# On-chip memory layout: pool order, an offset for the normalised-activation tile, and shared tags for small work tiles

A Trainium2 kernel in Tile, reviewed for correctness before it was run.

## The reference

~~~python
import math
import jax
import jax.numpy as jnp
from jax import lax
import numpy as np
D_MODEL = 1024
BATCH = 1
SEQ = 256
DEPTH = 4
N_MIXERS = 3
N_GDN = (DEPTH + 2) // 3
N_SB = (DEPTH + 1) // 3
N_DSA = DEPTH // 3
D_FF = 2816
NORM_EPS = 1e-6
ROPE_THETA = 500000.0
Q_BLOCK = 128
GDN_HEADS = 8
GDN_HEAD_DIM = 128
GDN_DIM = GDN_HEADS * GDN_HEAD_DIM
GDN_CONV = 4
GDN_CHUNK = 64
GDN_IN = 4 * GDN_DIM + 2 * GDN_HEADS
SB_HEADS = 8
SB_HEAD_DIM = 128
SB_DIM = SB_HEADS * SB_HEAD_DIM
DSA_HEADS = 8
DSA_Q_RANK = 384
DSA_KV_RANK = 256
DSA_ROPE_DIM = 32
DSA_NOPE_DIM = 96
DSA_QK_DIM = DSA_ROPE_DIM + DSA_NOPE_DIM
DSA_V_DIM = 128
DSA_IDX_HEADS = 8
DSA_IDX_DIM = 64
DSA_TOPK_MAX = 256
DSA_IN = DSA_Q_RANK + DSA_KV_RANK + DSA_ROPE_DIM + DSA_IDX_DIM + DSA_IDX_HEADS
kernel_name = 'hybrid_gdn_stickbreak_dsa_macaron'
def rmsnorm(x, g):
    xf = x.astype(jnp.float32)
    y = xf * lax.rsqrt(jnp.mean(xf * xf, axis=-1, keepdims=True) + NORM_EPS)
    return (y * g.astype(jnp.float32)).astype(x.dtype)
def l2norm(x):
    return x * lax.rsqrt(jnp.sum(x * x, axis=-1, keepdims=True) + NORM_EPS)
def rope(x, pos):
    r = x.shape[-1]
    half = r // 2
    inv_freq = ROPE_THETA ** (-jnp.arange(half, dtype=jnp.float32) * (2.0 / r))
    ang = pos.astype(jnp.float32)[:, None] * inv_freq[None, :]
    shape = (pos.shape[0],) + (1,) * (x.ndim - 3) + (half,)
    cos = jnp.cos(ang).reshape(shape)
    sin = jnp.sin(ang).reshape(shape)
    xf = x.astype(jnp.float32)
    x1, x2 = xf[..., :half], xf[..., half:]
    return jnp.concatenate([x1 * cos - x2 * sin, x2 * cos + x1 * sin], axis=-1).astype(x.dtype)
def partial_rope(x, pos):
    r = x.shape[-1] // 4
    return jnp.concatenate([rope(x[..., :r], pos), x[..., r:]], axis=-1)
def swiglu(h, w_gu, w_down):
    gate, up = jnp.split(h @ w_gu, 2, axis=-1)
    return (jax.nn.silu(gate) * up) @ w_down
def causal_depthwise_conv(x, w):
    kw, ch = w.shape
    return lax.conv_general_dilated(
        x, w[:, None, :].astype(x.dtype), window_strides=(1,), padding=[(kw - 1, 0)],
        dimension_numbers=('NWC', 'WIO', 'NWC'), feature_group_count=ch)
def to_blocks(t, block):
    b, s = t.shape[:2]
    return jnp.swapaxes(t.reshape((b, s // block, block) + t.shape[2:]), 0, 1)
def from_blocks(t):
    nb, b, blk = t.shape[:3]
    return jnp.swapaxes(t, 0, 1).reshape((b, nb * blk) + t.shape[3:])
def chunk_gated_delta_rule(q, k, v, g, beta):
    bsz, seq, nh, dk = q.shape
    dv = v.shape[-1]
    c = GDN_CHUNK
    n = seq // c
    def chunks(t):
        return jnp.moveaxis(t.reshape((bsz, n, c, nh) + t.shape[3:]), 3, 1)
    q, k, v, g, beta = chunks(q), chunks(k), chunks(v), chunks(g), chunks(beta)
    g_cum = jnp.cumsum(g, axis=-1)
    incl = jnp.tril(jnp.ones((c, c), dtype=bool))
    strict = jnp.tril(jnp.ones((c, c), dtype=bool), -1)
    seg = g_cum[..., :, None] - g_cum[..., None, :]
    decay = jnp.where(incl, jnp.exp(jnp.where(incl, seg, 0.0)), 0.0)
    kk = jnp.einsum('bhnid,bhnjd->bhnij', k, k)
    lower = jnp.where(strict, beta[..., :, None] * kk * decay, 0.0)
    eye = jnp.eye(c, dtype=jnp.float32)
    rhs = jnp.concatenate([v * beta[..., None], k * (beta * jnp.exp(g_cum))[..., None]], axis=-1)
    sol = lax.linalg.triangular_solve(lower + eye, rhs, left_side=True, lower=True, unit_diagonal=True)
    u_in, w = sol[..., :dv], sol[..., dv:]
    qk = jnp.einsum('bhnid,bhnjd->bhnij', q, k) * decay
    q_dec = q * jnp.exp(g_cum)[..., None]
    k_dec = k * jnp.exp(g_cum[..., -1:] - g_cum)[..., None]
    g_tot = jnp.exp(g_cum[..., -1])
    xs = tuple(jnp.moveaxis(t, 2, 0) for t in (u_in, w, qk, q_dec, k_dec, g_tot))
    def step(state, inp):
        u_c, w_c, qk_c, qd_c, kd_c, gt_c = inp
        u = u_c - jnp.einsum('bhck,bhkv->bhcv', w_c, state)
        o = jnp.einsum('bhck,bhkv->bhcv', qd_c, state) + jnp.einsum('bhcj,bhjv->bhcv', qk_c, u)
        state = state * gt_c[..., None, None] + jnp.einsum('bhck,bhcv->bhkv', kd_c, u)
        return state, o
    state0 = jnp.zeros((bsz, nh, dk, dv), jnp.float32)
    _, o = lax.scan(step, state0, xs)
    return jnp.transpose(o, (1, 0, 3, 2, 4)).reshape(bsz, seq, nh, dv)
def gated_deltanet(h, w_in, conv_w, a_log, dt_bias, norm_g, w_out):
    bsz, seq, _ = h.shape
    proj = h @ w_in
    qkv = jax.nn.silu(causal_depthwise_conv(proj[..., :3 * GDN_DIM], conv_w))
    z = proj[..., 3 * GDN_DIM:4 * GDN_DIM]
    b_logit = proj[..., 4 * GDN_DIM:4 * GDN_DIM + GDN_HEADS].astype(jnp.float32)
    a = proj[..., 4 * GDN_DIM + GDN_HEADS:].astype(jnp.float32)
    def heads(t):
        return t.reshape(bsz, seq, GDN_HEADS, GDN_HEAD_DIM).astype(jnp.float32)
    q, k, v = (heads(t) for t in jnp.split(qkv, 3, axis=-1))
    q = l2norm(q) * GDN_HEAD_DIM ** -0.5
    k = l2norm(k)
    beta = jax.nn.sigmoid(b_logit)
    g = -jnp.exp(a_log.astype(jnp.float32)) * jax.nn.softplus(a + dt_bias.astype(jnp.float32))
    o = chunk_gated_delta_rule(q, k, v, g, beta)
    o = rmsnorm(o, norm_g) * jax.nn.silu(heads(z))
    return o.reshape(bsz, seq, GDN_DIM).astype(h.dtype) @ w_out
def stick_breaking_attention(h, w_in, w_out):
    bsz, seq, _ = h.shape
    q, k, v = (t.reshape(bsz, seq, SB_HEADS, SB_HEAD_DIM).astype(jnp.float32)
               for t in jnp.split(h @ w_in, 3, axis=-1))
    scale = SB_HEAD_DIM ** -0.5
    key_pos = jnp.arange(seq)
    def block(args):
        q_blk, t0 = args
        z = jnp.einsum('bqhd,bkhd->bhqk', q_blk, k) * scale
        q_pos = t0 + jnp.arange(Q_BLOCK)
        earlier = key_pos[None, :] < q_pos[:, None]
        log_beta = jax.nn.log_sigmoid(z)
        log_fail = jnp.where(earlier, log_beta - z, 0.0)
        log_a = log_beta + lax.cumsum(log_fail, axis=3, reverse=True) - log_fail
        att = jnp.where(earlier, jnp.exp(log_a), 0.0)
        return jnp.einsum('bhqk,bkhd->bqhd', att, v)
    starts = jnp.arange(seq // Q_BLOCK, dtype=jnp.int32) * Q_BLOCK
    o = from_blocks(lax.map(block, (to_blocks(q, Q_BLOCK), starts)))
    return o.reshape(bsz, seq, SB_DIM).astype(h.dtype) @ w_out
def dsa_sparse_attention(h, w_in, cq_g, ckv_g, kidx_g, w_uq, w_qidx, w_uk, w_uv, w_out):
    bsz, seq, _ = h.shape
    topk = min(DSA_TOPK_MAX, seq // 4)
    pos = jnp.arange(seq)
    proj = h @ w_in
    o1 = DSA_Q_RANK
    o2 = o1 + DSA_KV_RANK
    o3 = o2 + DSA_ROPE_DIM
    o4 = o3 + DSA_IDX_DIM
    c_q = rmsnorm(proj[..., :o1], cq_g)
    c_kv = rmsnorm(proj[..., o1:o2], ckv_g)
    k_rope = rope(proj[..., o2:o3], pos)
    k_idx = partial_rope(rmsnorm(proj[..., o3:o4], kidx_g), pos).astype(jnp.float32)
    w_idx = proj[..., o4:].astype(jnp.float32) * (DSA_IDX_HEADS ** -0.5 * DSA_IDX_DIM ** -0.5)
    q = (c_q @ w_uq).reshape(bsz, seq, DSA_HEADS, DSA_QK_DIM)
    q_rope = rope(q[..., :DSA_ROPE_DIM], pos)
    q_nope = q[..., DSA_ROPE_DIM:]
    q_idx = partial_rope((c_q @ w_qidx).reshape(bsz, seq, DSA_IDX_HEADS, DSA_IDX_DIM), pos)
    q_abs = jnp.einsum('bshn,chn->bshc', q_nope, w_uk.reshape(DSA_KV_RANK, DSA_HEADS, DSA_NOPE_DIM))
    q_lat = jnp.concatenate([q_abs, q_rope], axis=-1).astype(jnp.float32)
    k_lat = jnp.concatenate([c_kv, k_rope], axis=-1).astype(jnp.float32)
    scale = DSA_QK_DIM ** -0.5
    batch_ix = jnp.arange(bsz)[:, None, None]
    def block(args):
        qi, wi, ql, t0 = args
        q_pos = t0 + jnp.arange(Q_BLOCK)
        logits = jnp.einsum('bqhd,bkd->bqhk', qi, k_idx)
        score = jnp.einsum('bqh,bqhk->bqk', wi, jax.nn.relu(logits))
        score = jnp.where(pos[None, None, :] <= q_pos[None, :, None], score, -jnp.inf)
        _, idx = lax.top_k(score, topk)
        sel = k_lat[batch_ix, idx]
        att = jnp.einsum('bqhr,bqkr->bqhk', ql, sel) * scale
        att = jnp.where((idx <= q_pos[None, :, None])[:, :, None, :], att, -jnp.inf)
        p = jax.nn.softmax(att, axis=-1)
        return jnp.einsum('bqhk,bqkc->bqhc', p, sel[..., :DSA_KV_RANK])
    starts = jnp.arange(seq // Q_BLOCK, dtype=jnp.int32) * Q_BLOCK
    o_lat = from_blocks(lax.map(block, (to_blocks(q_idx.astype(jnp.float32), Q_BLOCK),
                                        to_blocks(w_idx, Q_BLOCK),
                                        to_blocks(q_lat, Q_BLOCK), starts)))
    o = jnp.einsum('bshc,chv->bshv', o_lat,
                   w_uv.reshape(DSA_KV_RANK, DSA_HEADS, DSA_V_DIM).astype(jnp.float32))
    return o.reshape(bsz, seq, DSA_HEADS * DSA_V_DIM).astype(h.dtype) @ w_out
def setup_inputs(seed: int = 0) -> dict:
    key = jax.random.key(seed)
    ks = jax.random.split(key, 26)
    f32 = jnp.float32
    def dense(k, shape):
        return jax.random.normal(k, shape, f32) * shape[-2] ** -0.5
    def gain(k, shape):
        return 1.0 + 0.02 * jax.random.normal(k, shape, f32)
    x = jax.random.normal(ks[0], (BATCH, SEQ, D_MODEL), f32)
    dt = jnp.exp(jax.random.uniform(ks[12], (N_GDN, GDN_HEADS), f32, math.log(1e-3), math.log(1e-1)))
    return {
        'x': x,
        'ffn1_norm': gain(ks[1], (DEPTH, D_MODEL)),
        'ffn1_w_gu': dense(ks[2], (DEPTH, D_MODEL, 2 * D_FF)),
        'ffn1_w_down': dense(ks[3], (DEPTH, D_FF, D_MODEL)),
        'mix_norm': gain(ks[4], (DEPTH, D_MODEL)),
        'ffn2_norm': gain(ks[5], (DEPTH, D_MODEL)),
        'ffn2_w_gu': dense(ks[6], (DEPTH, D_MODEL, 2 * D_FF)),
        'ffn2_w_down': dense(ks[7], (DEPTH, D_FF, D_MODEL)),
        'gdn_w_in': dense(ks[8], (N_GDN, D_MODEL, GDN_IN)),
        'gdn_conv': jax.random.normal(ks[10], (N_GDN, GDN_CONV, 3 * GDN_DIM), f32) * GDN_CONV ** -0.5,
        'gdn_a_log': jnp.log(jax.random.uniform(ks[11], (N_GDN, GDN_HEADS), f32, 1.0, 16.0)),
        'gdn_dt_bias': dt + jnp.log(-jnp.expm1(-dt)),
        'gdn_norm': gain(ks[13], (N_GDN, GDN_HEAD_DIM)),
        'gdn_w_out': dense(ks[9], (N_GDN, GDN_DIM, D_MODEL)),
        'sb_w_in': dense(ks[14], (N_SB, D_MODEL, 3 * SB_DIM)),
        'sb_w_out': dense(ks[15], (N_SB, SB_DIM, D_MODEL)),
        'dsa_w_in': dense(ks[16], (N_DSA, D_MODEL, DSA_IN)),
        'dsa_cq_norm': gain(ks[17], (N_DSA, DSA_Q_RANK)),
        'dsa_ckv_norm': gain(ks[18], (N_DSA, DSA_KV_RANK)),
        'dsa_kidx_norm': gain(ks[19], (N_DSA, DSA_IDX_DIM)),
        'dsa_w_uq': dense(ks[20], (N_DSA, DSA_Q_RANK, DSA_HEADS * DSA_QK_DIM)),
        'dsa_w_qidx': dense(ks[21], (N_DSA, DSA_Q_RANK, DSA_IDX_HEADS * DSA_IDX_DIM)),
        'dsa_w_uk': dense(ks[22], (N_DSA, DSA_KV_RANK, DSA_HEADS * DSA_NOPE_DIM)),
        'dsa_w_uv': dense(ks[23], (N_DSA, DSA_KV_RANK, DSA_HEADS * DSA_V_DIM)),
        'dsa_w_out': dense(ks[24], (N_DSA, DSA_HEADS * DSA_V_DIM, D_MODEL)),
        'final_norm': gain(ks[25], (D_MODEL,)),
    }
def reference(x, ffn1_norm, ffn1_w_gu, ffn1_w_down, mix_norm, ffn2_norm, ffn2_w_gu, ffn2_w_down,
              gdn_w_in, gdn_conv, gdn_a_log, gdn_dt_bias, gdn_norm, gdn_w_out,
              sb_w_in, sb_w_out,
              dsa_w_in, dsa_cq_norm, dsa_ckv_norm, dsa_kidx_norm, dsa_w_uq, dsa_w_qidx,
              dsa_w_uk, dsa_w_uv, dsa_w_out, final_norm):
    for i in range(DEPTH):
        kind, j = i % N_MIXERS, i // N_MIXERS
        x = x + 0.5 * swiglu(rmsnorm(x, ffn1_norm[i]), ffn1_w_gu[i], ffn1_w_down[i])
        h = rmsnorm(x, mix_norm[i])
        if kind == 0:
            m = gated_deltanet(h, gdn_w_in[j], gdn_conv[j], gdn_a_log[j], gdn_dt_bias[j],
                               gdn_norm[j], gdn_w_out[j])
        elif kind == 1:
            m = stick_breaking_attention(h, sb_w_in[j], sb_w_out[j])
        else:
            m = dsa_sparse_attention(h, dsa_w_in[j], dsa_cq_norm[j], dsa_ckv_norm[j],
                                     dsa_kidx_norm[j], dsa_w_uq[j], dsa_w_qidx[j],
                                     dsa_w_uk[j], dsa_w_uv[j], dsa_w_out[j])
        x = x + m.astype(x.dtype)
        x = x + 0.5 * swiglu(rmsnorm(x, ffn2_norm[i]), ffn2_w_gu[i], ffn2_w_down[i])
    return rmsnorm(x, final_norm)
_drawn_inputs = setup_inputs
def setup_inputs(seed=0):
    import zlib
    import numpy as np
    out = dict(_drawn_inputs(seed))
    spreads = {}
    factors = {'ffn2_norm': 2.726,
     'dsa_cq_norm': 3.508,
     'dsa_ckv_norm': 8.0,
     'dsa_kidx_norm': 3.599,
     'final_norm': 2.795}
    for name, (base, spread) in spreads.items():
        noise = np.random.default_rng([zlib.crc32(name.encode()), seed]).standard_normal(out[name].shape)
        drawn = base * np.exp(spread * noise) if base else spread * noise
        out[name] = jnp.asarray(drawn.astype(out[name].dtype))
    for name, factor in factors.items():
        out[name] = (out[name] * factor).astype(out[name].dtype)
    return out
~~~

## The kernel before

This version passed the check below.

Parts that the change does not touch are left out, as marked.

~~~python
import math
from contextlib import ExitStack
import numpy as np
import concourse.bacc as bacc
import concourse.bass as bass
import concourse.tile as tile
from concourse import mybir
from concourse.bass_utils import run_bass_kernel_spmd
F32 = mybir.dt.float32
F32R = mybir.dt.float32r
BF16 = mybir.dt.bfloat16
F16 = mybir.dt.float16
I32 = mybir.dt.int32
AF = mybir.ActivationFunctionType
ALU = mybir.AluOpType
AX = mybir.AxisListType
P = 128
T = 256
D = 1024
KT = D // P
F = 2816
NS = F // 256
H = 8
EPS = 1e-6
BIG = 1e30
RS = 1024.0
# ... lines 27 to 35 left out
    def mm3(self, out, w, x, stop):
        self.mm(out, w[0], x[0], False)
        self.mm(out, w[1], x[0], False)
        self.mm(out, w[0], x[1], stop)
    def tr(self, out, x):
        self.nc.tensor.transpose(out, x, self.k.ident)
        self.k.now += 0.11
    def v2(self):
        return self.t.rearrange("p (a b) -> p a b", b=256)
    def v4(self):
        return self.t.rearrange("p (a b) -> p a b", b=128)
class Trunk:
    def __init__(self, tc, ctx, a):
        self.tc, self.nc, self.a = tc, tc.nc, a
        nc = self.nc
        pool = lambda **k: ctx.enter_context(tc.tile_pool(**k))
        self.const = pool(name="const", bufs=1)
        self.raw = pool(name="raw", bufs=3)
        self.hip = pool(name="hi", bufs=10)
        self.lop = pool(name="lo", bufs=10)
        self.big = pool(name="big", bufs=8)
        self.wk = pool(name="wk", bufs=2)
        self.ps = pool(name="ps", bufs=4, space=bass.MemoryType.PSUM)
        self.side, self.now = [], 0.0
        self.act_set("silu_and_others")
        c = self.const
        self.x = c.tile([P, KT, T], F32, name="x")
        self.gains = c.tile([P, 13, KT], F32, name="gains")
        self.ones = c.tile([P, P], F32, name="ones")
        nc.gpsimd.memset(self.ones, 1.0)
        self.ident = c.tile([P, P], F32, name="ident")
        bf = c.tile([P, 2, P], BF16, name="bf")
        self.identb, self.scap = (bf[:, i] for i in range(2))
        hf = c.tile([P, 3, P], F16, name="hf")
        self.identh, self.identk, self.m1 = (hf[:, i] for i in range(3))
        self.consts = ((self.ident, a["ident"]), (bf, a["bf"]), (hf, a["hf"]))
        self.pad = c.tile([P, T], F32, name="pad")
        nc.gpsimd.memset(self.pad, 0.0)
        self.pcs = [c.tile([P, 2, 3 + T], F32, name="pc%d" % i) for i in range(2)]
        for pc in self.pcs:
            nc.gpsimd.memset(pc[:, :, :3], 0.0)
    def table(self, name):
        t = self.wk.tile([P, 1024], F32, name="tab", tag="tab", bufs=1)
# ... lines 79 to 81 left out
    def b8(self, name, dt=F32):
        return self.big.tile([P, 8, T], dt, name=name, tag="b8")
    def w5(self, name, dt=F32):
        return self.wk.tile([P, 512], dt, name=name, tag="w5", bufs=6)
    def w2(self, name, dt=F32, tag="wa"):
        return self.wk.tile([P, 256], dt, name=name, tag=tag, bufs=6)
    def small(self, name, shape, dt=F32, bufs=2, tag=None):
        return self.wk.tile(shape, dt, name=name, tag=tag or name, bufs=bufs)
    def bank(self, tag="A"):
        return Bank(self, self.ps.tile([P, 512], F32, name="bank" + tag, tag=tag))
    def add(self, gen, delay=0.0):
        self.side.append([self.now + delay, gen])
    def due(self, g):
        return (0.0 if g[0]() else math.inf) if callable(g[0]) else g[0]
# ... lines 96 to 116 left out
        self.tc.keep_in_program_order(self.nc.scalar.preload_act_table_set(name))
    def chunk(self, src, w=2048, pw=512, pool=(), parts=1):
        r = self.raw.tile([P, 2048], F32, name="r", tag="r")
        for i in range(0, w, w // parts):
            self.nc.sync.dma_start(r[:, i:i + w // parts], src[:, i:i + w // parts])
        return [self.piece(r[:, i * pw:(i + 1) * pw], pw, i in pool) for i in range(w // pw)]
    def piece(self, src, pw=512, pool=False):
        h = self.hip.tile([P, 512], F32R, name="h", tag="h")
        l = self.lop.tile([P, 512], F32R, name="l", tag="l")
        self.nc.scalar.activation(h[:, :pw], src, AF.Copy)
        (self.nc.gpsimd if pool else self.nc.vector).tensor_sub(l[:, :pw], src, h[:, :pw].bitcast(F32))
        return h, l
    def first_chunk(self, src, n):
        nc = self.nc
        r = self.raw.tile([P, 2048], F32, name="r", tag="r")
        part = lambda i: r[:, i * 512:(i + 1) * 512]
        load = lambda i: nc.sync.dma_start(part(i), src[:, i * 512:(i + 1) * 512])
        xs = lambda i: nc.sync.dma_start(self.x[:, 2 * i:2 * i + 2], self.a["x"][:, 2 * i:2 * i + 2])
        load(0), xs(0), nc.sync.dma_start(self.gains, self.a["gains"])
        xs(1), load(1), xs(2), xs(3), load(2), load(3)
        xg, pieces = self.xg_tiles(), []
        for i in range(4):
            if i % 2 == 0:
                pieces.append(self.piece(part(i // 2)))
            for j in (2 * i, 2 * i + 1):
                self.norm_tile(xg, n, j)
        pieces += [self.piece(part(i)) for i in (2, 3)]
        return pieces, xg
    @staticmethod
    def sub(pieces, c, n, pw=512):
        h, l = pieces[c // pw]
        o = c % pw
        return h[:, o:o + n], l[:, o:o + n]
    def split(self, dh, dl, src):
        self.nc.scalar.activation(dh, src, AF.Copy)
        self.nc.vector.tensor_sub(dl, src, dh.bitcast(F32))
    def rsqrt(self, a, n):
        nc = self.nc
        y = self.small("rs_y%d" % n, [P, n])
        t = self.small("rs_t%d" % n, [P, n])
        nc.vector.tensor_scalar(y.bitcast(I32), a.bitcast(I32), -0.5, float(0x5F3759DF), op0=ALU.mult, op1=ALU.add)
        for _ in range(3):
            nc.vector.tensor_mul(t, y, y)
            nc.vector.scalar_tensor_tensor(t, t, -0.5, a, op0=ALU.mult, op1=ALU.mult)
            nc.vector.scalar_tensor_tensor(y, t, 1.5, y, op0=ALU.add, op1=ALU.mult)
        return y
    def xg_tiles(self):
        self.x2 = self.big.tile([P, KT, 2 * T], F32R, name="x2", tag="xg", bufs=1)
        return [(self.x2[:, j, :T], self.x2[:, j, T:]) for j in range(KT)]
    def norm_tile(self, xg, n, j):
        g = self.gains[:, n, j:j + 1]
        xh, xl = xg[j]
        self.nc.scalar.activation(xh, self.x[:, j], AF.Copy, scale=g)
        self.nc.vector.scalar_tensor_tensor(xl, self.x[:, j], g, xh.bitcast(F32), op0=ALU.mult, op1=ALU.subtract)
    def norm_in(self, n):
        xg = self.xg_tiles()
        for j in (0, 2, 4, 6, 1, 3, 5, 7):
            self.norm_tile(xg, n, j)
        return xg
    def spread(self, cols):
        b = self.bank()
        for i, c in enumerate(cols):
            b.tr(b.t[:, i * P:(i + 1) * P], c.to_broadcast([P, P]))
        return b
    def rstd(self, st):
        nc = self.nc
        sq = self.b8("sq")
        for j in range(4):
            nc.scalar.activation(sq[:, 2 * j:2 * j + 2], self.x[:, 2 * j:2 * j + 2], AF.Square)
        nc.gpsimd.tensor_add(sq[:, 0:2], sq[:, 0:2], sq[:, 2:4])
        nc.gpsimd.tensor_add(sq[:, 0:2], sq[:, 0:2], sq[:, 4:6])
        nc.gpsimd.tensor_add(sq[:, 0:2], sq[:, 0:2], sq[:, 6:8])
        nc.gpsimd.tensor_add(sq[:, 0], sq[:, 0], sq[:, 1])
        yield self.lat_sum
        b = self.bank()
        for t in range(2):
            b.mm(b.t[:, t * P:(t + 1) * P], sq[:, 0, t * P:(t + 1) * P], self.ones)
        a = self.small("ms", [P, 2])
        nc.vector.tensor_scalar(a, b.v4()[:, :2, 0], 1.0 / D, EPS, op0=ALU.mult, op1=ALU.add)
        y = self.rsqrt(a, 2)
# ... lines 197 to 209 left out
    korder = (0, 2, 4, 6, 1, 3, 5, 7)
    def tiles2(self, pieces, xg, order=None):
        b = self.bank("G")
        for m in range(2):
            for q, j in enumerate(order or self.korder):
                b.mm3(b.t[:, m * T:(m + 1) * T], self.sub(pieces, m * D + j * P, P), xg[j], q == KT - 1)
                if q % 2:
                    self.pump()
        return b
    def tile_wide(self, pieces, m, order=None):
        b = self.bank("G")
        for q, j in enumerate(order or self.korder):
            wh, wl = self.sub(pieces, m * D + j * P, P)
            b.mm(b.t, wh, self.x2[:, j], False)
            b.mm(b.t[:, T:], wl, self.x2[:, j, :T], q == KT - 1)
            if q % 2:
                self.pump()
        return b
    def rows(self, acc, pieces, a2, last, done=None):
        order = [(f, j) for j in self.korder for f in range(2)] if last else [(f, j) for f in range(2) for j in self.korder]
        for q, (f, j) in enumerate(order):
            half = acc[j // 2].t[:, (j % 2) * T:(j % 2 + 1) * T]
            acc[j // 2].mm3(half, self.sub(pieces, f * D + j * P, P), a2[f], last and f == 1)
            if last and f == 1:
                self.nc.vector.scalar_tensor_tensor(self.x[:, j], half, self.scale, self.x[:, j], op0=ALU.mult, op1=ALU.add)
                if done:
                    done(j)
            if q % 2:
                self.pump()
    def ffn(self, w, n, first=False, done=None):
        nc = self.nc
        if first:
            c0, xg = self.first_chunk(w[0, 0], n)
        else:
            c0, xg = None, self.norm_in(n)
        st = {}
        if not first:
            self.add(self.rstd(st))
        def gu(s):
            for f in range(2):
                order = range(KT) if first and s + f == 0 else None
                c = c0 if c0 and s + f == 0 else self.chunk(w[s, f], parts=4 if first and s == 0 else 1)
                if first and s == 0 and f:
                    for t, src in self.consts:
                        nc.sync.dma_start(t, src)
                e = self.w5("e")
                for m in range(2):
                    b = self.tile_wide(c, m, order=order)
                    nc.scalar.activation(e[:, m * T:(m + 1) * T], b.t[:, :T], AF.Copy)
                    nc.vector.tensor_add(e[:, m * T:(m + 1) * T], e[:, m * T:(m + 1) * T], b.t[:, T:])
                late.append(e)
                if first and s + f == 0:
                    self.add(self.rstd(st))
                if s > 0:
                    self.wait(lambda: "rb" in st)
                if "rb" in st:
                    while late:
                        acts.append(act(late.pop(0)))
        def act(e):
            e2 = e.rearrange("p (a b) -> p a b", b=T)
# ... lines 270 to 284 left out
    def out_proj(self, w, heads):
        self.scale = 1.0
        for c in range(4):
            pieces = self.chunk(w[c])
            self.wait(lambda: {2 * c, 2 * c + 1} <= heads.keys())
            if c == 0:
                acc = [self.bank("G") for _ in range(4)]
            self.rows(acc, pieces, (heads[2 * c], heads[2 * c + 1]), c == 3)
    def gdn(self, i, n):
        nc, a = self.nc, self.a
# ... lines 295 to 299 left out
        nc.sync.dma_start(conv, a["gdn_conv"][i])
        ad = self.small("ad", [P, 2, 8], bufs=1)
        nc.sync.dma_start(ad, a["gdn_ad"][i])
        gn = self.small("gn", [P, 1], bufs=1)
        nc.sync.dma_start(gn, a["gdn_norm"][i])
        bah, bal = self.small("bah", [P, 8, 16], F32R, 1), self.small("bal", [P, 8, 16], F32R, 1)
        self.split(bah, bal, wba)
        xg = self.norm_in(n)
        st = {}
        self.add(self.rstd(st))
        bba = self.bank()
        for j in range(KT):
            bba.mm3(bba.t[:16, :T], (bah[:, j], bal[:, j]), xg[j], j == KT - 1)
        four = lambda name: self.big.tile([P, 4, 4, P], F32, name=name, tag="b8")
        LL = self.big.tile([P, 4, 2, 4, P], F16, name="LL", tag="b8")
        XX = self.big.tile([P, 4, 2, 4, P], F16, name="XX", tag="b8")
        kT = self.b8("kT")
        E = four("E")
        qT = self.b8("qT")
        kx = self.big.tile([P, 2, 4, 2, P], F32, name="kx", tag="b8")
        v, XF = four("v"), four("XF")
        eGb = self.small("m4", [P, 4, 2, P], bufs=1)
        sm = lambda name: self.small(name, [P, 4, 2, 2], bufs=1)
        beta, z, e, sp, g, nG, eG = (sm(x) for x in ("beta", "gz", "ge", "gsp", "gg", "nG", "eG"))
        dl, ea = self.small("dl", [P, 4, 2], bufs=1), self.small("ea", [P, 4, 2], bufs=1)
        def gates():
            ba = self.pad
# ... lines 327 to 332 left out
            for t in range(2):
                nc.scalar.activation(beta[:, :, t], v[:, 0, :, t], AF.Exp, scale=-1.0)
                nc.vector.tensor_add(z[:, :, t], v[:, 1, :, t], ad[:, 1].rearrange("p (c m) -> p c m", m=2))
            nc.vector.tensor_scalar(beta, beta, 1.0, None, op0=ALU.add)
            nc.vector.reciprocal(beta, beta)
            nc.scalar.activation(e, z, AF.Abs)
            nc.scalar.activation(e, e, AF.Exp, scale=-1.0)
            nc.scalar.activation(e, e, AF.Ln, bias=self.ones[:, :1])
            nc.vector.scalar_tensor_tensor(sp, z, 0.0, e, op0=ALU.max, op1=ALU.add)
            self.tc.keep_in_program_order(nc.scalar.activation(ea, ad[:, 0].rearrange("p (c m) -> p c m", m=2), AF.Exp))
            for t in range(2):
                nc.vector.scalar_tensor_tensor(g[:, :, t], sp[:, :, t], -1.0, ea, op0=ALU.mult, op1=ALU.mult)
            yield 3.0
            bg = self.bank()
            bg.mm(bg.t[:, :16], triu, g.rearrange("p c t m -> p (c t m)"))
            bg.mm(bg.t[:, 16:24].rearrange("p (c m) -> p c m", m=2), self.ones, g[:, :, 0])
            G = bg.t[:, :16].rearrange("p (c t m) -> p c t m", c=4, t=2)
            nc.vector.tensor_scalar(nG, G, -1.0, None, op0=ALU.mult)
            nc.vector.tensor_add(dl, bg.t[:, 16:24].rearrange("p (c m) -> p c m", m=2), nG[:, :, 0])
            nc.scalar.activation(dl, dl, AF.Exp)
            nc.scalar.activation(eG, G, AF.Exp)
            nc.vector.tensor_copy(e, G)
# ... lines 355 to 377 left out
                for o in (2, 3):
                    nc.vector.scalar_tensor_tensor(dst[:, m], pc[:, m, o:o + T], w(m, o), dst[:, m], op0=ALU.mult, op1=ALU.add)
            nc.scalar.activation(dst, dst, AF.Silu)
        def transposed(src):
            b = self.bank()
            for r in range(4):
                b.tr(b.t[:, r * P:(r + 1) * P], src[:, r % 2, (r // 2) * P:(r // 2 + 1) * P])
            return b
        def keys(c):
            k2 = kT[:, 2 * c:2 * c + 2]
            bk = transposed(k2)
            s4 = self.small("s4", [P, 4])
            junk = self.w2("junk", tag="wb")
            for r in range(4):
                nc.scalar.activation(junk[:, :P], bk.t[:, r * P:(r + 1) * P], AF.Square, accum_out=s4[:, r:r + 1])
            nc.vector.tensor_scalar(s4, s4, EPS, None, op0=ALU.add)
            y = self.rsqrt(s4, 4)
            yield lambda: "gates" in st
            A = self.w5("A").rearrange("p (r i) -> p r i", r=4)
            nc.gpsimd.tensor_mul(A, E[:, c], beta[:, c].rearrange("p t m -> p (t m)")[:, :, None].to_broadcast([P, 4, P]))
            ks = self.small("ks", [P, 2])
            nc.vector.tensor_mul(ks, y[:, :2], dl[:, c])
            yield self.g_new
            nc.vector.tensor_mul(kx[:, 0, c], bk.v4()[:, :2], ks[:, :, None].to_broadcast([P, 2, P]))
            b = self.spread([y[:, t * 2 + m:t * 2 + m + 1] for m in range(2) for t in range(2)])
            nc.vector.tensor_mul(k2, k2, b.v2())
            nc.gpsimd.tensor_mul(kx[:, 1, c], k2[:, :, P:], eGb[:, c])
            yield self.g_mul
            bl = self.bank()
            for r in range(4):
                ks_ = k2[:, r % 2, (r // 2) * P:(r // 2 + 1) * P]
                bl.mm(bl.t[:, r * P:(r + 1) * P], ks_, ks_)
            nc.vector.tensor_mul(A, A, bl.v4())
            nc.gpsimd.affine_select(out=A, in_=A, compare_op=ALU.not_equal, fill=1.0, base=0, pattern=[[0, 4], [-1, P]],
                                    channel_multiplier=1)
            Ah, Al, X, XT = LL[:, c, 0], LL[:, c, 1], XX[:, c, 0], XX[:, c, 1]
            nc.scalar.activation(Ah, A, AF.Copy)
            nc.vector.tensor_mul(XT, Ah, self.m1[:, None, :].to_broadcast([P, 4, P]))
            nc.vector.tensor_sub(Al, A, Ah)
            yield 4.0
            b = self.bank()
# ... lines 419 to 423 left out
            for lv, s in enumerate((2, 4, 8, 16, 32, 64)):
# ... lines 425 to 431 left out
                Y = self.w2("Y", F16)
# ... lines 433 to 444 left out
            b = self.bank()
            for r in range(4):
                b.mm(b.t[:, r * P:(r + 1) * P], Ah[:, r], X[:, r], False)
                b.mm(b.t[:, r * P:(r + 1) * P], Al[:, r], X[:, r])
            R = self.wk.tile([P, 4, P], F16, name="R", tag="R", bufs=2)
            nc.vector.scalar_tensor_tensor(R, b.v4(), -RS, identk[:, None, :].to_broadcast([P, 4, P]), op0=ALU.mult, op1=ALU.add)
            X1 = self.wk.tile([P, 4, P], F16, name="X1", tag="wb", bufs=6)
            for src, dst in ((XT, X1), (X1, XF[:, c])):
                yield self.g_inv
                b = self.bank()
                for r in range(4):
                    b.mm(b.t[:, r * P:(r + 1) * P], self.identk, XT[:, r], False)
                    b.mm(b.t[:, r * P:(r + 1) * P], R[:, r], src[:, r])
                nc.scalar.activation(dst, b.v4(), AF.Copy, scale=1.0 / RS)
            st["k", c] = True
        def values(c, vT):
            b = transposed(vT)
            nc.scalar.activation(v[:, c], b.v4(), AF.Copy)
            st["v", c] = True
            yield 0
        qs = sm("qs")
        def queries(c):
            q2 = qT[:, 2 * c:2 * c + 2]
            bq = transposed(q2)
            q4 = self.small("q4", [P, 4])
            junk = self.w2("junk", tag="wb")
            for r in range(4):
                nc.scalar.activation(junk[:, :P], bq.t[:, r * P:(r + 1) * P], AF.Square, accum_out=q4[:, r:r + 1])
            nc.gpsimd.tensor_mul(eGb[:, c], eGb[:, c], q2[:, :, P:])
            b = self.bank()
            for r in range(4):
                h, ts = 2 * c + r % 2, slice((r // 2) * P, (r // 2 + 1) * P)
                b.mm(b.t[:, r * P:(r + 1) * P], kT[:, h, ts], qT[:, h, ts])
            nc.vector.tensor_mul(E[:, c], E[:, c], b.v4())
            yield 0.6
            nc.vector.tensor_scalar(q4, q4, EPS, None, op0=ALU.add)
            y = self.rsqrt(q4, 4)
            nc.vector.tensor_scalar(qs[:, c].rearrange("p t m -> p (t m)"), y, P ** -0.5, None, op0=ALU.mult)
            st["q", c] = True
        st["o"] = {}
        def delta(c):
# ... lines 486 to 493 left out
            rr = self.w2("rr", tag="wb").rearrange("p (m a) -> p m a", m=2)
            nc.vector.tensor_mul(u0, b.v4()[:, :2], beta[:, c, 0, :, None].to_broadcast([P, 2, P]))
            yield 1.0
            b = self.bank()
# ... lines 498 to 511 left out
            for m in range(2):
                b.mm(at(b, m), XF[:, c, 2 + m], rr[:, m])
            nc.vector.tensor_mul(u1, b.v4()[:, :2], beta[:, c, 1, :, None].to_broadcast([P, 2, P]))
            yield 1.0
            for m in range(2):
# ... lines 517 to 519 left out
            for r in range(4):
                nc.scalar.activation(junk[:, :P], at(bo, r), AF.Square, accum_out=s4[:, r:r + 1])
            a4 = self.small("a4", [P, 4])
            q4 = qs[:, c].rearrange("p t m -> p (t m)")
            nc.vector.tensor_mul(a4, q4, q4)
            nc.vector.tensor_mul(a4, a4, s4)
            nc.vector.tensor_scalar(a4, a4, 1.0 / P, EPS, op0=ALU.mult, op1=ALU.add)
            y = self.rsqrt(a4, 4)
            f = self.small("f4", [P, 4])
            nc.vector.tensor_mul(f, y, q4)
# ... lines 530 to 542 left out
        for kind, c in self.gdn_order:
            b = self.tiles2(self.chunk(a["gdn_in"][i, kind * 4 + c], pool=self.pool_lo), xg)
            self.wait(lambda: "rb" in st)
            if kind == 0:
# ... lines 547 to 571 left out
    def sb(self, n):
        nc, a = self.nc, self.a
        tab = self.table("tab_sb")
        nones, lower = tab[:, P:2 * P], tab[:, 2 * P:3 * P]
        xg = self.norm_in(n)
        self.act_set("natural_log_exp_and_others")
        ntri = self.small("ntri", [P, P], F32R, 1, "bah")
        nc.scalar.activation(ntri, tab[:, :P], AF.Copy)
        v = self.big.tile([P, 2, D], F32, name="v", tag="b8")
        st = {}
        self.add(self.rstd(st))
        for hf in range(2):
            bs = [self.bank("G") for _ in range(2)]
            for c in range(2):
                pieces = self.chunk(a["sb_v"][hf, c])
                for j in range(4):
                    wh, wl = pieces[j]
                    xh, xl = xg[4 * c + j]
                    for t in range(2):
                        ts = slice(t * P, (t + 1) * P)
# ... lines 592 to 630 left out
        for h in range(H):
            b = self.tiles2(self.chunk(a["sb_qk"][h]), xg)
            qk = self.w5("qk")
            nc.vector.scalar_tensor_tensor(qk[:, :T], b.t[:, :T], P ** -0.5, rb, op0=ALU.mult, op1=ALU.mult)
            nc.vector.tensor_mul(qk[:, T:], b.t[:, T:], rb)
            self.add(attend(h, qk), self.s_qk)
        self.out_proj(a["sb_out"], heads)
        self.act_set("silu_and_others")
    def rms_factor(self, sq, n, ones, out):
        b = self.bank()
        for t in range(2):
            b.mm(b.t[:, t * P:(t + 1) * P], sq[:, t * P:(t + 1) * P], ones)
        m = self.small("ms", [P, 2])
        self.nc.vector.tensor_scalar(m, b.v4()[:, :2, 0], 1.0 / n, EPS, op0=ALU.mult, op1=ALU.add)
        self.nc.vector.tensor_copy(out, self.rsqrt(m, 2))
    def rowbc(self, y, r):
        s = self.spread([y[:, t:t + 1] for t in range(2)])
        self.nc.scalar.activation(r, s.t[:, :T], AF.Copy)
    def dsa(self, n):
        nc, a = self.nc, self.a
        tab = self.table("tab_dsa")
        C, S = tab[:, :T], tab[:, T:2 * T]
        perm, down64, ones64, ccap = (tab[:, (4 + i) * P:(5 + i) * P] for i in range(4))
        dg = self.small("dg", [P, 6], bufs=1)
        nc.sync.dma_start(dg, a["dsa_gains"])
        wi = self.small("wi", [P, 8, 8], bufs=1, tag="wba")
        nc.sync.dma_start(wi, a["dsa_widx"])
        wih, wil = self.small("wih", [P, 8, 8], F32R, 1, "bah"), self.small("wil", [P, 8, 8], F32R, 1, "bal")
        xg = self.norm_in(n)
        self.act_set("natural_log_exp_and_others")
        self.split(wih, wil, wi)
        st, fl = {}, set()
        self.add(self.rstd(st))
        self.width = 12
        lat = self.b8("lat")
        lath, latl = self.b8("lath", F32R), self.b8("latl", F32R)
        sq = self.b8("sq")
        fs = self.b8("fs")
        K, Q = self.b8("K"), self.b8("Q")
        m4 = self.small("m4", [P, 8, P], bufs=1)
        score = m4[:, :4].rearrange("p (t a) b -> p t (a b)", t=2)
        kidx = m4[:, 4:].rearrange("p (e a) b -> p e (a b)", e=2)
        wx = self.small("wx", [P, 16], bufs=1)
        fac = self.small("fac", [P, 3, 2], bufs=1)
        fkv, fk, tmpk = (fs[:, i] for i in range(3))
        scl = self.small("scl", [P, 2], bufs=1)
        def idx_weights():
            bw = self.bank()
            for j in self.korder:
                bw.mm3(bw.t[:8, :T], (wih[:, j], wil[:, j]), xg[j], j == self.korder[-1])
            wt = self.pad
            nc.vector.scalar_tensor_tensor(wt[:8], bw.t[:8, :T], 8 ** -0.5 * 64 ** -0.5, st["rb"][:8], op0=ALU.mult, op1=ALU.mult)
            yield 1.0
            bx = self.bank()
            for t in range(2):
                bx.tr(bx.t[:, t * P:(t + 1) * P], wt[:, t * P:(t + 1) * P])
            nc.vector.tensor_copy(wx.rearrange("p (t h) -> p t h", t=2), bx.v4()[:, :2, :8])
        def weights():
            yield lambda: "fq" in fl
            w2 = wx.rearrange("p (t h) -> p t h", t=2)
            nc.vector.tensor_mul(w2, w2, fac[:, 0, :, None].to_broadcast([P, 2, 8]))
            nc.vector.tensor_scalar(scl, fac[:, 0], P ** -0.5, None, op0=ALU.mult)
            fl.add("wx")
        def latents(c, b):
            two = lat[:, 2 * c:2 * c + 2]
            nc.vector.tensor_mul(two, b.v2(), st["rb"][:, None, :].to_broadcast([P, 2, T]))
            nc.scalar.activation(sq[:, 2 * c:2 * c + 2], two, AF.Square)
            for s in (2 * c, 2 * c + 1):
                if s != 3:
                    nc.scalar.activation(lath[:, s], lat[:, s], AF.Copy, scale=dg[:, s:s + 1])
                    nc.vector.scalar_tensor_tensor(latl[:, s], lat[:, s], dg[:, s:s + 1], lath[:, s].bitcast(F32),
                                                   op0=ALU.mult, op1=ALU.subtract)
        def factor(name, i, srcs, n, ones, row):
# ... lines 704 to 707 left out
            yield 1.0 + 0.8 * (len(srcs) - 1)
            self.rms_factor(sq[:, srcs[0]], n, ones, fac[:, i])
            yield self.lat_newton
            if row is not None:
                self.rowbc(fac[:, i], row)
            fl.add(name)
        def index_keys():
            yield lambda: "fk" in fl
            misc, ki = lat[:, 3], lat[:, 6]
            nc.vector.scalar_tensor_tensor(ki, misc, dg[:, 3:4], fk, op0=ALU.mult, op1=ALU.mult)
            yield 1.0
            b = self.bank()
# ... lines 720 to 733 left out
        def index_scores(pr, b):
# ... lines 735 to 741 left out
            nc.gpsimd.tensor_add(qi[:96], qi[:96], tmp[:96])
            yield lambda: {"kidx", "wx"} <= fl
            for e in range(2):
                yield 1.6
                h = 2 * pr + e
                b = self.bank()
                b.mm(b.t[:, :P], qi[:, :P], kidx[:, e, :P])
                b.mm(b.t[:, P:P + T], qi[:, P:], kidx[:, e])
                r = self.w5("relu")
                nc.scalar.activation(r[:, :384], b.t[:, :384], AF.Relu)
                for t, (lo, w) in enumerate(((0, P), (P, T))):
                    wh = wx[:, t * 8 + h:t * 8 + h + 1]
                    if h == 0:
                        nc.vector.tensor_scalar(score[:, t, :w], r[:, lo:lo + w], wh, None, op0=ALU.mult)
                    else:
                        nc.vector.scalar_tensor_tensor(score[:, t, :w], r[:, lo:lo + w], wh, score[:, t, :w],
                                                       op0=ALU.mult, op1=ALU.add)
            fl.add(("score", pr))
        neg = self.wk.tile([P, 2, T], BF16, name="neg", tag="R", bufs=2)
        def select():
            yield lambda: all(("score", i) in fl for i in range(4))
            parts = []
            for t, w in ((1, T), (0, P)):
                nc.vector.tensor_tensor(score[:, t, w - P:w], score[:, t, w - P:w], ccap, op=ALU.min)
                parts.append((t, w, score[:, t, :w], self.small("m8", [P, 8])))
            for _ in range(8):
                for t, w, s, m8 in parts:
                    nc.vector.max(m8, s)
                for t, w, s, m8 in parts:
                    nc.vector.match_replace(s, m8, s, -3.4e38)
                yield 1.0
            for t, w, s, m8 in parts:
                nc.vector.tensor_scalar(s, s, -3.35e38, BIG, op0=ALU.is_le, op1=ALU.mult)
            nc.vector.tensor_scalar(neg[:, 1, :P], score[:, 1, :P], -BIG, None, op0=ALU.add)
            for t, w, s, m8 in parts:
                nc.vector.scalar_tensor_tensor(neg[:, t, w - P:w], score[:, t, w - P:w], -BIG, ccap, op0=ALU.add, op1=ALU.min)
            yield 1.0
            fl.add("neg")
        def queries(e, b):
            q2 = Q[:, 2 * e:2 * e + 2]
            nc.scalar.activation(q2, b.v2(), AF.Copy)
            yield 1.0
            b = self.bank()
            b.mm(b.v2(), perm, q2)
            t2 = self.w5("qtmp").rearrange("p (m t) -> p m t", m=2)
            nc.vector.tensor_mul(t2[96:], b.v2()[96:], S[96:, None, :].to_broadcast([32, 2, T]))
            nc.gpsimd.tensor_mul(q2[96:], q2[96:], C[96:, None, :].to_broadcast([32, 2, T]))
            nc.gpsimd.tensor_add(q2[96:], q2[96:], t2[96:])
            fl.add(("Q", e))
        heads = {}
        def attend(h):
            yield lambda: ("Q", h // 2) in fl
            b = self.bank()
            b.mm(b.t[:, :P], Q[:, h, :P], K[:, h, :P], False)
            b.mm(b.t[:, P:384], Q[:, h, P:], K[:, h], False)
            yield lambda: "neg" in fl
            b.mm(b.t[:, :P], self.identb, neg[:, 0, :P])
            b.mm(b.t[:, P:384], self.identb, neg[:, 1])
            p = self.w5("p")
            mx, sm = self.small("mx", [P, 2], bufs=4), self.small("sm", [P, 2], bufs=4)
            parts = ((0, P), (P, T))
            for t, (lo, w) in enumerate(parts):
                nc.vector.tensor_reduce(mx[:, t:t + 1], b.t[:, lo:lo + w], axis=AX.X, op=ALU.max, negate=True)
            nc.vector.tensor_mul(mx, mx, scl)
            for t, (lo, w) in enumerate(parts):
                nc.scalar.activation(p[:, lo:lo + w], b.t[:, lo:lo + w], AF.Exp, bias=mx[:, t:t + 1], scale=scl[:, t:t + 1],
                                     accum_out=sm[:, t:t + 1])
            nc.vector.reciprocal(sm, sm)
            for t, (lo, w) in enumerate(parts):
                nc.vector.tensor_scalar(p[:, lo:lo + w], p[:, lo:lo + w], sm[:, t:t + 1], None, op0=ALU.mult)
            yield 3.2
            bt = self.bank()
            for i in range(3):
                bt.tr(bt.t[:, i * P:(i + 1) * P], p[:, i * P:(i + 1) * P])
            pT = self.w5("pT")
            nc.scalar.activation(pT[:, :384], bt.t[:, :384], AF.Copy)
            yield 1.0
            yield lambda: "v" in fl
            bo = self.bank()
            hs = slice(h * P, (h + 1) * P)
# ... lines 822 to 825 left out
        def project(c):
            return self.tiles2(self.chunk(a["dsa_in"][c]), xg)
        def project_q(hf):
            pieces = self.chunk(a["dsa_uq"][hf], 1536, 384)
            for e in range(2):
                b = self.bank("G")
                for m in range(2):
                    for j in range(3):
                        b.mm3(b.t[:, m * T:(m + 1) * T], self.sub(pieces, (2 * e + m) * 384 + j * P, P, 384),
                              (lath[:, j], latl[:, j]), j == 2)
                    self.pump()
# ... lines 837 to 846 left out
        self.add(weights())
        pieces = self.chunk(a["dsa_qidx"], 1536, 384)
        for pr in range(4):
            b = self.bank("G")
            for j in range(3):
                b.mm3(b.t[:, :T], self.sub(pieces, pr * 384 + j * P, P, 384), (lath[:, j], latl[:, j]), j == 2)
            self.pump()
            self.add(index_scores(pr, b))
# ... lines 855 to 857 left out
        project_q(0)
        pieces = self.chunk(a["dsa_uk"], 1536, 384)
        self.wait(lambda: {"fkv", "kidx"} <= fl)
        for hp in range(4):
            b = self.bank("G")
            for m in range(2):
                for j in range(2):
                    b.mm3(b.t[:96, m * T:(m + 1) * T], self.sub(pieces, (2 * hp + m) * 192 + j * 96, 96, 384),
                          (lath[:, 4 + j], latl[:, 4 + j]), j == 1)
                self.pump()
# ... lines 868 to 870 left out
        v = self.big.tile([P, 2, D], F32, name="v", tag="b8")
        oh, ol = self.b8("oh", F32R), self.b8("ol", F32R)
        for h in range(H):
            self.add(attend(h))
        pieces = self.chunk(a["dsa_uv"])
        self.width = self.dsa_width
        for t in range(2):
            ts = slice(t * P, (t + 1) * P)
            for hf in range(2):
                b = self.bank("G")
                for j in range(2):
                    wh, wl = pieces[2 * j + hf]
                    b.mm(b.t, lath[:, 4 + j, ts], wh, False)
                    b.mm(b.t, lath[:, 4 + j, ts], wl, False)
                    b.mm(b.t, latl[:, 4 + j, ts], wh, j == 1)
                    self.pump()
                nc.scalar.activation(v[:, t, hf * 512:(hf + 1) * 512], b.t, AF.Copy, scale=fac[:, 1, t:t + 1])
        fl.add("v")
        self.out_proj(a["dsa_out"], heads)
# ... lines 890 to 896 left out
    def final(self, out):
# ... lines 898 to 900 left out
        def done(j):
            p = len(tiles)
            tiles.append(j)
            nc.scalar.activation(sq[:, p], self.x[:, j], AF.Square)
            if j >= 6:
                nc.scalar.activation(y[:, j], self.x[:, j], AF.Copy, scale=self.gains[:, 12, j:j + 1])
            if 1 < p < 6:
                (nc.vector, nc.gpsimd)[p % 2].tensor_add(sq[:, p % 2], sq[:, p % 2], sq[:, p])
            if p < KT - 1:
                return
            b = self.bank("G")
            for i in (0, 6, 1, 7):
                for t in range(2):
                    b.mm(b.t[:, t * P:(t + 1) * P], sq[:, i, t * P:(t + 1) * P], self.ones, i == 7)
            a = self.small("ms", [P, 2])
            nc.vector.tensor_scalar(a, b.v4()[:, :2, 0], 1.0 / D, EPS, op0=ALU.mult, op1=ALU.add)
            r = self.rsqrt(a, 2)
# ... lines 918 to 929 left out
PLAN = []
# ... lines 931 to 956 left out
def pack(x, ffn1_norm, ffn1_w_gu, ffn1_w_down, mix_norm, ffn2_norm, ffn2_w_gu, ffn2_w_down,
# ... lines 958 to 1022 left out
    C, S = np.ones((128, T), f32), np.zeros((128, T), f32)
# ... lines 1024 to 1029 left out
def kernel(**inputs):
# ... lines 1031 to 1033 left out
    for n, v in ins.items():
        v = np.ascontiguousarray(v)
        arrays["in_" + n] = v
        aps[n] = nc.dram_tensor("in_" + n, v.shape, mybir.dt.from_np(v.dtype), kind="ExternalInput").ap()
    out = nc.dram_tensor("out_y", (P, KT, T), F32, kind="ExternalOutput").ap()
    with tile.TileContext(nc) as tc:
        trunk(tc, aps, out)
    r = run_bass_kernel_spmd(nc, [arrays], core_ids=[0])
# ... lines 1042 to 1044 left out
~~~

## The change

The change moves the large activation pool to a different SBUF address by placing it after the work pool and a small spacer. It also widens the `xg` tile so that the feed-forward blocks can hold their normalised input 16 elements further in than the mixers do. To pay for those bytes, small tiles whose lifetimes do not meet now share tags across phases, and the softmax maximum and sum become two halves of one tile. The arithmetic is meant to stay the same, instruction for instruction.

~~~diff
--- before.py
+++ after.py
@@ -52,10 +52,11 @@
         self.const = pool(name="const", bufs=1)
         self.raw = pool(name="raw", bufs=3)
         self.hip = pool(name="hi", bufs=10)
         self.lop = pool(name="lo", bufs=10)
+        self.wk = pool(name="wk", bufs=2)
+        pool(name="gap", bufs=1).tile([P, 8], F32, name="gap")
         self.big = pool(name="big", bufs=8)
-        self.wk = pool(name="wk", bufs=2)
         self.ps = pool(name="ps", bufs=4, space=bass.MemoryType.PSUM)
         self.side, self.now = [], 0.0
         self.act_set("silu_and_others")
         c = self.const
@@ -133,9 +134,9 @@
         load = lambda i: nc.sync.dma_start(part(i), src[:, i * 512:(i + 1) * 512])
         xs = lambda i: nc.sync.dma_start(self.x[:, 2 * i:2 * i + 2], self.a["x"][:, 2 * i:2 * i + 2])
         load(0), xs(0), nc.sync.dma_start(self.gains, self.a["gains"])
         xs(1), load(1), xs(2), xs(3), load(2), load(3)
-        xg, pieces = self.xg_tiles(), []
+        xg, pieces = self.xg_tiles(16), []
         for i in range(4):
             if i % 2 == 0:
                 pieces.append(self.piece(part(i // 2)))
             for j in (2 * i, 2 * i + 1):
@@ -159,18 +160,19 @@
             nc.vector.tensor_mul(t, y, y)
             nc.vector.scalar_tensor_tensor(t, t, -0.5, a, op0=ALU.mult, op1=ALU.mult)
             nc.vector.scalar_tensor_tensor(y, t, 1.5, y, op0=ALU.add, op1=ALU.mult)
         return y
-    def xg_tiles(self):
-        self.x2 = self.big.tile([P, KT, 2 * T], F32R, name="x2", tag="xg", bufs=1)
+    def xg_tiles(self, o=0):
+        t = self.big.tile([P, 64 + KT * 2 * T], F32R, name="x2", tag="xg", bufs=1)
+        self.x2 = t[:, o:o + KT * 2 * T].rearrange("p (j t) -> p j t", j=KT)
         return [(self.x2[:, j, :T], self.x2[:, j, T:]) for j in range(KT)]
     def norm_tile(self, xg, n, j):
         g = self.gains[:, n, j:j + 1]
         xh, xl = xg[j]
         self.nc.scalar.activation(xh, self.x[:, j], AF.Copy, scale=g)
         self.nc.vector.scalar_tensor_tensor(xl, self.x[:, j], g, xh.bitcast(F32), op0=ALU.mult, op1=ALU.subtract)
-    def norm_in(self, n):
-        xg = self.xg_tiles()
+    def norm_in(self, n, o=0):
+        xg = self.xg_tiles(o)
         for j in (0, 2, 4, 6, 1, 3, 5, 7):
             self.norm_tile(xg, n, j)
         return xg
     def spread(self, cols):
@@ -240,9 +242,9 @@
         nc = self.nc
         if first:
             c0, xg = self.first_chunk(w[0, 0], n)
         else:
-            c0, xg = None, self.norm_in(n)
+            c0, xg = None, self.norm_in(n, 16)
         st = {}
         if not first:
             self.add(self.rstd(st))
         def gu(s):
@@ -394,9 +396,9 @@
             y = self.rsqrt(s4, 4)
             yield lambda: "gates" in st
             A = self.w5("A").rearrange("p (r i) -> p r i", r=4)
             nc.gpsimd.tensor_mul(A, E[:, c], beta[:, c].rearrange("p t m -> p (t m)")[:, :, None].to_broadcast([P, 4, P]))
-            ks = self.small("ks", [P, 2])
+            ks = self.small("ks", [P, 2], tag="ms")
             nc.vector.tensor_mul(ks, y[:, :2], dl[:, c])
             yield self.g_new
             nc.vector.tensor_mul(kx[:, 0, c], bk.v4()[:, :2], ks[:, :, None].to_broadcast([P, 2, P]))
             b = self.spread([y[:, t * 2 + m:t * 2 + m + 1] for m in range(2) for t in range(2)])
@@ -461,9 +463,9 @@
             b = transposed(vT)
             nc.scalar.activation(v[:, c], b.v4(), AF.Copy)
             st["v", c] = True
             yield 0
-        qs = sm("qs")
+        qs = self.small("qs", [P, 4, 2, 2], bufs=1, tag="gsp")
         def queries(c):
             q2 = qT[:, 2 * c:2 * c + 2]
             bq = transposed(q2)
             q4 = self.small("q4", [P, 4])
@@ -650,9 +652,9 @@
         nc, a = self.nc, self.a
         tab = self.table("tab_dsa")
         C, S = tab[:, :T], tab[:, T:2 * T]
         perm, down64, ones64, ccap = (tab[:, (4 + i) * P:(5 + i) * P] for i in range(4))
-        dg = self.small("dg", [P, 6], bufs=1)
+        dg = self.small("dg", [P, 6], bufs=1, tag="ea")
         nc.sync.dma_start(dg, a["dsa_gains"])
         wi = self.small("wi", [P, 8, 8], bufs=1, tag="wba")
         nc.sync.dma_start(wi, a["dsa_widx"])
         wih, wil = self.small("wih", [P, 8, 8], F32R, 1, "bah"), self.small("wil", [P, 8, 8], F32R, 1, "bal")
@@ -669,12 +671,12 @@
         K, Q = self.b8("K"), self.b8("Q")
         m4 = self.small("m4", [P, 8, P], bufs=1)
         score = m4[:, :4].rearrange("p (t a) b -> p t (a b)", t=2)
         kidx = m4[:, 4:].rearrange("p (e a) b -> p e (a b)", e=2)
-        wx = self.small("wx", [P, 16], bufs=1)
-        fac = self.small("fac", [P, 3, 2], bufs=1)
+        wx = self.small("wx", [P, 16], bufs=1, tag="beta")
+        fac = self.small("fac", [P, 3, 2], bufs=1, tag="dl")
         fkv, fk, tmpk = (fs[:, i] for i in range(3))
-        scl = self.small("scl", [P, 2], bufs=1)
+        scl = self.small("scl", [P, 2], bufs=1, tag="ad")
         def idx_weights():
             bw = self.bank()
             for j in self.korder:
                 bw.mm3(bw.t[:8, :T], (wih[:, j], wil[:, j]), xg[j], j == self.korder[-1])
@@ -762,9 +764,9 @@
             yield lambda: all(("score", i) in fl for i in range(4))
             parts = []
             for t, w in ((1, T), (0, P)):
                 nc.vector.tensor_tensor(score[:, t, w - P:w], score[:, t, w - P:w], ccap, op=ALU.min)
-                parts.append((t, w, score[:, t, :w], self.small("m8", [P, 8])))
+                parts.append((t, w, score[:, t, :w], self.small("m8", [P, 8], tag="a4")))
             for _ in range(8):
                 for t, w, s, m8 in parts:
                     nc.vector.max(m8, s)
                 for t, w, s, m8 in parts:
@@ -797,9 +799,9 @@
             yield lambda: "neg" in fl
             b.mm(b.t[:, :P], self.identb, neg[:, 0, :P])
             b.mm(b.t[:, P:384], self.identb, neg[:, 1])
             p = self.w5("p")
-            mx, sm = self.small("mx", [P, 2], bufs=4), self.small("sm", [P, 2], bufs=4)
+            mx, sm = (lambda w: (w[:, :2], w[:, 2:]))(self.small("mx", [P, 4], bufs=4))
             parts = ((0, P), (P, T))
             for t, (lo, w) in enumerate(parts):
                 nc.vector.tensor_reduce(mx[:, t:t + 1], b.t[:, lo:lo + w], axis=AX.X, op=ALU.max, negate=True)
             nc.vector.tensor_mul(mx, mx, scl)
~~~

## The check

The check is the build for the chip, then a run in the instruction-level simulator with its race detector on. The run must end, and the outputs must be finite and agree with the reference within bounds. The ways it can end:

A. it passes
B. a data race: two accesses to the same memory (SBUF, PSUM or DRAM) that nothing orders, a PSUM bank conflict among them
C. a semaphore race: a wait that different increments can meet, or an increment or clear that is not ordered with a wait and can change what the wait sees
D. deadlock or hang: instructions wait on each other for ever, whether the build finds the cycle, the simulator stops, or the run times out
E. NaN or inf turns up in an output or on the way
F. wrong values: finite, but they differ from the reference by more than the check allows
G. a read of memory that was never written or still holds another tile's data, or an access out of bounds
H. the build refuses the kernel: no space, an operand or instruction that the hardware rules do not allow, or a check of the builder such as low-precision accumulation
I. the chip stops the program with an error

## The review, before the run

**Shared single-slot tags (highest risk).** Each pair needs disjoint lifetimes in the order in which the code writes.

- `qs` on `gsp`: `sp` is last read visibly in `scalar_tensor_tensor(g[:, :, t], sp[:, :, t], -1.0, ea, ...)`, before `gates` reaches `yield 3.0`. `queries` reads `E[:, c]` and `eGb[:, c]`, which need `G` from the later part of `gates`. So every write of `qs` follows the last read of `sp`. The `tile()` call for `qs` comes before `gates` runs, but a slot is taken at the first write. The second GDN layer's `sp` waits for the first layer's `delta` reads of `qs`.
- `dg` on `ea`, `wx` on `beta`, `fac` on `dl`, `scl` on `ad`: GDN is layers 0 and 3, DSA is layer 2. `out_proj` waits on `heads.keys()`, so all of a mixer's generators that feed heads are traced before the next phase. The order is GDN, DSA, GDN for each slot, with no overlap.
- The `dg` and `ad` loads on the sync queue now wait for an older phase's readers. Those readers are earlier in program order and depend only on earlier loads, so no cycle forms.
- The `bufs` value is 1 on both sides of each pair. Shapes differ (24 bytes against 32 for `dg`/`ea` and `fac`/`dl`), and a slot takes the larger size.

**Two-slot tags.** `ks` on `ms` has 2 slots, as `ks` had before. The GDN `rstd` use of `ms` precedes `"rb"`, which precedes `gates`, which `keys` awaits through `yield lambda: "gates" in st`. The next `ms` user is the following FFN. `m8` on `a4` has two live tiles and two slots; `a4` is used only in GDN's `delta`.

**Merged `mx`/`sm`.** The tile is `[P, 4]` with `bufs=4`. The reductions write columns 0 and 1, and the Exp activations read those as bias and write 2 and 3 through `accum_out`. `reciprocal(sm, sm)` follows on VectorE. All of it sits between two yields, so one slot per `attend` is enough, and no column is read before it is written.

**Widened `xg`.** The tile has 64 + 8·512 = 4160 columns. The view is `t[:, o:o + 4096]` with `o` 0 or 16, so it ends at 4112 at most. `norm_tile` writes both halves of all eight `j`, which covers exactly what `tile_wide` and `mm3` read. The unused columns are never read, so their NaN fill does not travel. Both `self.x2` and the returned pairs come from the same view. The offset is 64 bytes, a multiple of the element size, which is the start rule on the Trainium skill's "SBUF — State Buffer" page.

**Space.** With 32-byte slots the savings are `ks` 64, `qs` 64, `dg` 32, `wx` 64, `fac` 32, `scl` 32, `m8` 64 and `sm` 128, together 480 bytes. The additions are 256 for `xg` and 32 for the spacer, together 288. The total falls by 192 bytes per partition, and the earlier version already fitted.

**PSUM, semaphores, numerics.** Banks, matmul flags and tags `A` and `G` are untouched. All semaphores are generated from the traced accesses. No operand value or operation changes, so the error margin is that of the version that passed.

**Least trusted place.** `pool(name="gap", bufs=1).tile([P, 8], F32, name="gap")` is never written or read, so it never takes a slot and its release has no accessors. A strict builder could object to that. If the builder ignores it instead, only the address of `big` moves, and nothing depends on that address for correctness. A second doubt is a use of `sp` in the omitted part of `gates`; that would still precede `queries`.

Chances: A 0.85, B 0.01, C 0.01, D 0.04, E 0.01, F 0.02, G 0.02, H 0.03, I 0.01.

Forecast: A

## The result

The version passed the check. It also gave the right result on a Trainium2 chip.

## Which parts matter

Each of these was run through the same check:

- the change without its part at lines 56 to 57 (from `self.big = pool(name="big", bufs=8)`) of the kernel before: passed the check
- the change without its part at lines 654 to 676 (from `dg = self.small("dg", [P, 6], bufs=1)`) of the kernel before: passed the check
- the change without its part at lines 766 to 801 (from `parts.append((t, w, score[:, t, :w], self.small("m8", [P, 8])))`) of the kernel before: passed the check

## Why

The change alters addresses, slot sharing and one view. It alters no operation and no operand value. What has to hold is that tiles sharing a slot are never live together, that the new slot waits form no cycle, that views stay inside their tiles, and that the pools still fit.

**`qs` on tag `gsp`.** `sp` is the tile with that tag. Its last visible read is `scalar_tensor_tensor(g[:, :, t], sp[:, :, t], -1.0, ea, ...)`, before `yield 3.0` in `gates`. `qs` is first written near the end of `queries`, after that generator has used `E[:, c]` and `eGb[:, c]`. The `tile()` call for `qs` comes earlier, but the slot is taken at the first write. A read of `sp` after that write could have been a slot wait that never ends, if that read depended on the write. Part of `gates` is left out; the pass says that no such wait happens there.

**DSA tiles on GDN tags.** `dg`, `wx`, `fac` and `scl` take the slots of `ea`, `beta`, `dl` and `ad`. GDN is layers 0 and 3 and DSA is layer 2. `out_proj` waits for `{2 * c, 2 * c + 1} <= heads.keys()`, so a mixer that ends in it has its head work traced before the next mixer starts. DSA's call is shown; GDN's is not among the printed lines, so for GDN this is an inference. Borrowing a tag that DSA itself keeps live, such as `m4`, would have asked one slot to hold two live tiles (not run).

**`ks` on `ms`, `m8` on `a4`.** Both tags have two slots, as `ks` and `m8` had before. `select` uses both as written: two `nc.vector.max` calls write two `m8` tiles before either `match_replace` reads one. With a one-slot tag the second write would wait for the first tile's release (not run). As far as the printed lines show, the `ms` tile of GDN's `rstd` is used before `"rb"` is set, and the next FFN's comes after `out_proj`; the lines that set `"rb"` and start `keys` are left out.

**`mx` and `sm` in one tile.** Columns 0–1 hold the maximum and columns 2–3 the sum. The reductions write the first pair. Exp reads it as bias and writes the second pair through `accum_out`. A tile left at `[P, 2]` would make `w[:, 2:]` empty (not run).

**The `xg` view.** The tile has 64 + 4096 = 4160 columns, and the view ends at 16 + 4096 = 4112 at most. The returned pairs and `self.x2` come from one view, so `tile_wide` and `mm3` read what `norm_tile` wrote. Without the added 64 columns, offset 16 would run past the tile. If the pairs were cut at one offset and `self.x2` at another, `tile_wide` would read unwritten columns (both not run).

**Space.** With slots rounded to 32 bytes, the new tags and the merged `mx`/`sm` tile save 480 bytes per partition; `xg` and the spacer cost 288.

**What the runs decide.** Three parts were left out in turn: the one at the pool order, the one with the four DSA tags, and the one with `m8` and `mx`/`sm`. Each run passed, so none of the three is needed for the pass. On the same count, the second variant is 32 bytes below the earlier total and the third equals it, which agrees with both building.

**What is not settled.** No run leaves out the `xg` widening, `ks` on `ms` or `qs` on `gsp`; those rest on the reading and on the whole version passing. How the builder treats the never-written `gap` tile is shown only by its acceptance. Whether the moves change the speed is not shown.

## On a chip

A simulator pass alone does not show that the new start addresses behave on silicon; here a run on a Trainium2 chip gave the right result, as the result states. The 16-element offset of a 4-byte type also keeps the start rule on the Trainium skill's "SBUF — State Buffer" page. What the address moves do to timing rests on nothing shown.

## The review in hindsight

The forecast was right. The deciding step was to place each borrowed slot in trace order: `qs` after the last read of `sp`, and the four DSA tiles between two GDN layers, with the wait on `heads.keys()` in `out_proj` as the boundary. Counting live tiles against slots for `m8` (two against two) and bounding the `xg` view at 4112 of 4160 closed the deadlock and out-of-bounds suspicions.

At least one step was firmer than the visible code allows. The review says that `E[:, c]` and `eGb[:, c]` "need `G` from the later part of `gates`", but the lines that fill them are left out. The claim fits the visible `G` and `eG` code and the earlier version's pass, so it was an inference rather than a reading. The review did flag the related doubt about `sp` in the omitted part.

The place it trusted least, the spacer tile that is never written, proved harmless to the build.

## What to carry to other kernels

When small tiles are moved onto shared tags, list for each tag the last read of the old tile and the first write of the new one in the order the code writes them, and count live tiles against `bufs`. Compare first writes, not `tile()` calls, since the slot is taken at the first write. When a tile is widened and viewed at an offset, check that every reader and writer takes the same view and that the largest offset plus the length stays inside the tile. Add up the bytes saved and spent before trusting that the pools still fit.
